# A change to a kernel

A Trainium2 kernel in raw Bass. Each change is traced through the code before it is run; then its result is given, and at the end why.

## The inputs

From the reference program:

~~~python
D_MODEL = 1024
BATCH = 1
SEQ = 512
DEPTH = 2
GRID_W = 64
CTX_LEN = 256
N_MIXERS = 2
EXPAND = 2
D_BRANCH = EXPAND * D_MODEL
FNET_GROUPS = 8
FNET_GROUP_DIM = D_BRANCH // FNET_GROUPS
RET_QK_DIM = 256
RET_HEADS = D_MODEL // RET_QK_DIM
RET_V_DIM = D_BRANCH // RET_HEADS
RET_CHUNK = 128
RET_IN_DIM = 2 * RET_HEADS * RET_QK_DIM + 2 * D_BRANCH
ROPE_BASE = 10000.0
EPS = 1e-6
N_FNET_LAYERS = (DEPTH + 1) // 2
N_RET_LAYERS = DEPTH // 2
kernel_name = 'hybrid_fnet_retention_dit_trunk'
_drawn_inputs = setup_inputs
def setup_inputs(seed: int = 0) -> dict:
    key = jax.random.key(seed)
    ks = jax.random.split(key, 16)
    f32 = jnp.float32
    nrm = lambda k, s: jax.random.normal(k, s, f32)
    return {
        'x': nrm(ks[0], (BATCH, SEQ, D_MODEL)),
        'c': nrm(ks[1], (BATCH, D_MODEL)),
        'ctx': nrm(ks[2], (BATCH, CTX_LEN, D_MODEL)),
        'c_ctx': nrm(ks[3], (D_MODEL,)),
        'norm_g': 1.0 + 0.02 * nrm(ks[4], (DEPTH, D_MODEL)),
        'ada_w': nrm(ks[5], (DEPTH, D_MODEL, 3 * D_MODEL)) * (0.5 * D_MODEL ** -0.5),
        'ada_b': 0.01 * nrm(ks[6], (DEPTH, 3 * D_MODEL)),
        'fnet_w_in': nrm(ks[7], (N_FNET_LAYERS, D_MODEL, 2 * D_BRANCH)) * D_MODEL ** -0.5,
        'fnet_w_out': nrm(ks[8], (N_FNET_LAYERS, D_BRANCH, D_MODEL)) * D_BRANCH ** -0.5,
        'ret_w_in': nrm(ks[9], (N_RET_LAYERS, D_MODEL, RET_IN_DIM)) * D_MODEL ** -0.5,
        'ret_w_out': nrm(ks[10], (N_RET_LAYERS, D_BRANCH, D_MODEL)) * D_BRANCH ** -0.5,
        'ret_decay': (-5.0 - jnp.arange(RET_HEADS, dtype=f32))[None, None, :]
                     + 0.1 * nrm(ks[11], (N_RET_LAYERS, 2, RET_HEADS)),
        'final_g': 1.0 + 0.02 * nrm(ks[12], (D_MODEL,)),
    }
def setup_inputs(seed=0):
    import zlib
    import numpy as np
    out = dict(_drawn_inputs(seed))
    spreads = {}
    factors = {'norm_g': 6.865, 'ada_b': 4.977, 'final_g': 2.888}
    for name, (base, spread) in spreads.items():
        noise = np.random.default_rng([zlib.crc32(name.encode()), seed]).standard_normal(out[name].shape)
        drawn = base * np.exp(spread * noise) if base else spread * noise
        out[name] = __import__('jax').numpy.asarray(drawn.astype(out[name].dtype))
    for name, factor in factors.items():
        out[name] = (out[name] * factor).astype(out[name].dtype)
    return out
~~~

## The kernel

This version passes the check below. Parts that the changes do not touch are left out, as marked.

~~~python
from contextlib import ExitStack
import numpy as np
import concourse.bass as bass
from concourse import mybir
F32 = mybir.dt.float32
F32R = mybir.dt.float32r
I32 = mybir.dt.int32
ALU = mybir.AluOpType
ACT = mybir.ActivationFunctionType
P = 128
D = 1024
KT = D // P
LAT, CTX = 512, 256
TOK = LAT + CTX
TT = TOK // P
DB = 2048
FT = DB // P
GROUPS, GDIM = 8, 256
HEADS, QK, DV = 4, 256, 512
# ... lines 20 to 30 left out
SLOT_Z = SLOT_U + 2 * GROUPS
Z_PER = 6
SLOT_OUT0 = SLOT_Z + Z_PER * GROUPS
SLOT_HEAD = SLOT_OUT0 + 2 * KT
# ... lines 35 to 43 left out
DOTS = 4 * GROUPS
RING_OUT0, RING_HEAD, RING_OUT1 = SLOT_OUT0 - DOTS, SLOT_HEAD - DOTS, SLOT_OUT1 - DOTS
# ... lines 46 to 48 left out
DONE0 = 4
# ... lines 50 to 59 left out
    _, bufs, first, before = PHASES[phase]
# ... lines 61 to 104 left out
def build(nc, x_lat, x_ctx, x_rows, small_in, cond_in, decay_in, stream, tables_in, middle_in,
          middle_w_in, rope_in, out):
    ctx = ExitStack()
    with ctx:
        def sb(name, shape, dt=F32):
            return ctx.enter_context(nc.sbuf_tensor(name, shape, dt))
        def sem(name):
            return ctx.enter_context(nc.semaphore(name))
# ... lines 113 to 117 left out
        gate = sb("gate", [P, FT * TOK])
# ... lines 119 to 125 left out
        mod1 = sb("mod1", [P, 32, 2])
        amul = sb("amul", [P, 2, KT, 2])
        fmul = sb("fmul", [P, KT, 2])
        dc = sb("dc", [P, KT, 2])
        ones = sb("ones", [P, P])
        ident = sb("ident", [P, P])
        eps = sb("eps", [P, 1])
# ... lines 133 to 135 left out
        banks = ctx.enter_context(nc.psum_tensor("banks", [P, 8 * 512], F32))
        def bank(b, n=512, off=0, parts=P):
            return banks[0:parts, 512 * b + off:512 * b + off + n]
        def f32(ap):
            return ap.bitcast(F32)
        def one(ap, i):
            return ap[:, bass.ds(i, 1), :].rearrange("p a n -> p (a n)")
        h_hi = hreg[:, 0:KT * TOK].rearrange("p (k t) -> p k t", k=KT)
        h_lo = hreg[:, KT * TOK:2 * KT * TOK].rearrange("p (k t) -> p k t", k=KT)
        xl, xc = xreg[:, 0:KT * LAT], xreg[:, KT * LAT:KT * TOK]
        TAIL = 8192
        sq_t = gate[:, TAIL:TAIL + 2 * TOK].rearrange("p (b n) -> p b n", b=2)
        cos_t = gate[:, TAIL + 1536:TAIL + 2048]
        sin_t = gate[:, TAIL + 2048:TAIL + 2560]
        acc_t = gate[:, TAIL + 2560:TAIL + 2560 + TOK]
# ... lines 151 to 156 stand in the diff
            return kk if kk < 12 else kk - 12
        cond_rows = gate[:, 9216:9216 + 2 * D].rearrange("p (v n) -> p v n", v=2)
        gate1 = gate[:, 0:FT * LAT].rearrange("p (f t) -> p f t", f=FT)
        x3 = xl.rearrange("p (k t) -> p k t", k=KT)
        xc3 = xc.rearrange("p (k t) -> p k t", k=KT)
        x_tok = gate[:, 0:TT * D].rearrange("p (t n) -> p t n", t=TT)
        folded = gate[:, TT * D:TT * D + 3 * D].rearrange("p (i n) -> p i n", i=3)
        hf = [[hreg[:, (2 * part + kind) * KT * NF:(2 * part + kind + 1) * KT * NF].rearrange(
            "p (k n) -> p k n", k=KT) for kind in range(2)] for part in range(2)]
        hf_pair = [hreg[:, 2 * part * KT * NF:2 * (part + 1) * KT * NF].rearrange(
            "p (i k n) -> p i k n", i=2, k=KT) for part in range(2)]
        diag = gate[:, TT * D + P:TT * D + P + TOK]
        rstd0 = gate[:, TT * D + P + TOK:TT * D + P + 2 * TOK]
# ... lines 170 to 207 left out
        def g0(kk, part):
            r = wreg if kk < 8 else hreg
            o = (kk % 8) * 2 * TOK + part * TOK
            return r[:, o:o + TOK]
# ... lines 212 to 245 left out
        hi_done, split_done, slot_done = sem("hi_done"), sem("split_done"), sem("slot_done")
# ... lines 247 to 265 left out
        x_normed, h_made = sem("x_normed"), sem("h_made")
        hhi_done, hlo_done = sem("h_hi_done"), sem("h_lo_done")
        q_copied, ds_done = sem("q_copied"), sem("ds_done")
        nyq_vec = sem("nyq_vec")
        z_done, gated = sem("z_done"), sem("gated")
        ghi, glo = sem("g_hi_done"), sem("g_lo_done")
        x1_done, sq_done, acc_done = sem("x1_done"), sem("sq_done"), sem("acc_done")
        scaled, sum_sq_done = sem("x_scaled"), sem("sum_sq_done")
# ... lines 274 to 279 stand in the diff
        warm, pool_step = sem("root_table_loaded"), sem("gpsimd_step")
        step, rest_done, ln_done = sem("vector_step"), sem("rest_done"), sem("ln_done")
        turned, summed = sem("turned"), sem("turn_summed")
        qkhi, qklo = sem("qk_hi_done"), sem("qk_lo_done")
        z1_done, vhi, vlo = sem("z1_done"), sem("v_hi_done"), sem("v_lo_done")
        dist_set, expo_done, exp_done = sem("dist_set"), sem("expo_done"), sem("exp_done")
        strip_done = sem("strip_done")
# ... lines 287 to 295 left out
        def _(sp):
# ... lines 297 to 302 left out
            def used(t):
                if START[t] == "P":
                    sp.wait_ge(ada_used, START[:t].count("P") + 1)
                else:
                    sp.wait_ge(early_dot, 2 * START[:t].count("D") + 2)
# ... lines 308 to 355 left out
            for h in range(2):
                c = slice(LAT // 2 * h, LAT // 2 * (h + 1))
                for a, b in ((POOL_TILES, 6), (6, KT)):
                    sp.wait_ge(out_vec, (KT - POOL_TILES) * h + b - POOL_TILES)
                    sp.dma_start(out[a:b].rearrange("m p t -> p m t")[:, :, c],
                                 x3[:, a:b, c]).then_inc(s_out, 16)
                    if h == 0 and b == 6:
                        sp.wait_ge(out_pool, POOL_TILES)
                        sp.dma_start(out[0:POOL_TILES].rearrange("m p t -> p m t")[:, :, c],
                                     tmp_t[:, 0:POOL_TILES, c]).then_inc(s_out, 16)
            sp.wait_ge(s_out, 16 * 6)
        @block.gpsimd
        def _(pool):
            steps = [0]
            def link(instruction):
                steps[0] += 1
                instruction.then_inc(pool_step, 1)
                pool.wait_ge(pool_step, steps[0])
            def decay_first():
# ... lines 375 to 393 left out
                pool.tensor_scalar(d[7], d[3], -1.0, 1.0, ALU.mult, ALU.add).then_inc(rest_done, 1)
# ... lines 395 to 413 left out
            pool.memset(ones[:, :], 1.0).then_inc(ones_set, 1)
            pool.memset(mid_rows_f, 0.0).then_inc(mid_zero, 1)
            pool.memset(ident[:, :], 0.0).then_inc(ident_set, 1)
# ... lines 417 to 431 left out
            def fold_sum(n):
# ... lines 433 to 436 left out
                pool.tensor_tensor(fold[:, n % 2, 0:512], raw[:, buf, 0:512], raw[:, buf, 512:1024],
                                   ALU.add).then_inc(sum_done, 1)
# ... lines 439 to 446 left out
            for part in range(2):
                pool.memset(f32(mid_s[part]), 0.0).then_inc(mid_zero, 1)
# ... lines 449 to 457 left out
            for k in range(KT):
                pool.tensor_tensor(tmp_t[:, k, :], tmp_t[:, k, :], rstd0, ALU.mult).then_inc(x_normed, 1)
# ... lines 460 to 507 left out
            def norm_head(h):
                for i in range(1, 4):
# ... lines 510 to 512 left out
                    pool.tensor_tensor(head_rstd, head_rstd, p_f[:, i % 2, :],
                                       ALU.add).then_inc(oacc, 1)
# ... lines 515 to 519 left out
            def head(h, first):
                if not first:
                    norm_head(h - 1)
                def sums(n):
# ... lines 524 to 526 left out
                    pool.tensor_tensor(turn[2], turn[2], turn[3], ALU.add).then_inc(summed, 1)
# ... lines 528 to 540 left out
            for h in range(2):
                c = slice(LAT // 2 * h, LAT // 2 * (h + 1))
                pool.wait_ge(rstd_done, 3 + h)
# ... lines 544 to 548 left out
        def _(act):
            def hi(phase, n, r, i=0, per=0, halves=(0, 1)):
                buf, landed = raw_at(phase, n)
                act.wait_ge(s_raw[buf], raw_step(phase, per) * i + landed if per else landed)
                for a in halves:
                    c = slice(a * SLOT // 2, (a + 1) * SLOT // 2)
                    act.wait_ge(slot_done, 2 * r + (a + 1 - 4 + DONE0))
                    act.activation(ring[:, n % 2, 0, c], raw[:, buf, c], ACT.Copy).then_inc(hi_done, 1)
            def fold_hi(n):
                t = SLOT_U + n
                for a in range(2):
                    c = slice(a * SLOT // 2, (a + 1) * SLOT // 2)
                    act.wait_ge((sum_done, diff_done)[a], n + 1)
                    act.wait_ge(slot_done, 2 * t + (a + 1 - 4 + DONE0))
                    act.activation(ring[:, n % 2, 0, c], fold[:, n % 2, c], ACT.Copy).then_inc(hi_done, 1)
# ... lines 564 to 567 left out
            act.activation(small[:, 0:1], eps[:, :], ACT.Sqrt).then_inc(warm, 1)
            act.sem_inc(hi_done, 2 * SLOT_U)
            def x_root(t):
# ... lines 571 to 574 left out
                act.activation(tok_rstd[:, t:t + 1], tok_ss[:, t:t + 1], ACT.Sqrt, scale=1.0 / D,
                               bias=eps[:, :]).then_inc(tok_root, 1)
            def x_hi(i):
                for half, src in ((0, folded[:, i, :]), (1, x_tok[:, 2 * i + 1, :])):
                    act.wait_ge(pair_done, 2 * i + half + 1)
                    act.activation(xs[2 * i + half][:, 0, :], src, ACT.Copy).then_inc(xs_hi, 1)
# ... lines 581 to 583 left out
            act.activation(x_tok[:, 0, :], x_tok[:, 0, :], ACT.Copy,
                           scale=tok_rstd[:, 0:1]).then_inc(xa_done, 1)
# ... lines 586 to 591 left out
            act.activation(x_tok[:, 4, :], x_tok[:, 4, :], ACT.Copy,
                           scale=tok_rstd[:, 4:5]).then_inc(xa_done, 1)
# ... lines 594 to 599 left out
            for k in range(KT):
                act.wait_ge(dft_done, k + 1)
                b = 2 * (k % 3)
                src = banks[:, 512 * b:512 * b + 1024].rearrange("p (i n) -> p i n", i=2)
                for v, a, o, n in HF_PARTS:
                    act.activation(hf_pair[0][:, :, k, a:a + n], src[:, :, o:o + n], ACT.Copy,
                                   scale=fmul[:, k, v:v + 1]).then_inc(hf_hi, 1)
# ... lines 607 to 610 left out
            act.activation(feat[0], xreg[:, 0:FEAT_COLS], ACT.Copy).then_inc(feat_hi, 1)
            act.wait_ge(s_mid, 32)
            act.activation(mid_rows, mid_rows_f, ACT.Copy).then_inc(mid_hi, 1)
            act.activation(mid_w[0], mid_w_f, ACT.Copy).then_inc(mid_hi, 1)
            def u_hi(g):
                act.wait_ge(slot_done, 2 * (SLOT_U + 2 * g + 1) + 2 + DONE0)
                if g >= 2:
                    act.wait_ge(f_done, g - 1)
                for kind in range(2):
                    act.activation(u_s[g % 2][0][:, kind, :], bank(2 * (g % 2) + kind, NF),
                                   ACT.Copy).then_inc(u_hi_done, 1)
            def copy_q(g):
                act.wait_ge(f_done, g + 1)
                act.wait_ge(ds_done, 2 * g + 2)
                act.activation(q_f, bank(5, NF), ACT.Copy).then_inc(q_copied, 1)
            act.sem_inc(z_done, 8)
            act.wait_ge(rest_done, 1)
            act.activation(dk[:, 7, :], dk[:, 7, :], ACT.Ln).then_inc(ln_done, 1)
            for g in range(GROUPS):
# ... lines 630 to 639 left out
                if g == 0:
                    act.wait_ge(mid_mm, 1)
                    act.activation(mid_s[0][0:GROUPS, :], bank(7, NF, parts=GROUPS),
                                   ACT.Copy).then_inc(mid_s_hi, 1)
                    act.wait_ge(rstd_row_mm, 1)
                    act.activation(rstd0, banks[:, 4 * 512:4 * 512 + TOK], ACT.Copy).then_inc(rstd_row, 1)
            act.wait_ge(slot_done, 2 * SLOT_Z + DONE0)
            for k in range(KT):
                act.wait_ge(h_made, 2 * k + 2)
                act.activation(h_hi[:, k, :], tmp_t[:, k, :], ACT.Copy).then_inc(hhi_done, 1)
# ... lines 650 to 654 left out
            def g_hi(kk):
                act.wait_ge(gated, 8 * (kk // 2) + 8)
                act.activation(g0(kk, 0), gate0[:, gate0_at(kk), :], ACT.Copy).then_inc(ghi, 1)
            def gates(jj, q, split=None, first=False, last=False):
                j = 2 * jj + q
                if split is not None:
                    act.wait_ge(gated, 8 * split + 8)
                    for half in range(2):
                        act.activation(g0_hi_at(2 * split + half), one(gate0, 2 * split + half),
                                       ACT.Copy).then_inc(ghi, 1)
# ... lines 665 to 672 left out
                for half in range(2):
                    for a, b, src in ((0, LAT, bank(3 * q + half)),
                                      (LAT, TOK, bank(7 if first else 3 * q + 2, CTX, CTX * half))):
                        kk = 2 * j + half if split is not None else gate0_at(2 * j + half)
                        act.activation(one(gate0[:, :, a:b], kk), src, ACT.Silu).then_inc(z_done, 1)
            gates(0, 0, first=True)
            gates(0, 1)
            with act.Fori(1, 3) as jj:
                gates(jj, 0, 2 * jj - 2)
                gates(jj, 1, 2 * jj - 1)
            gates(3, 0)
            gates(3, 1, last=True)
            for kk in range(8, 14):
                g_hi(kk)
            hi("out0", 2, RING_OUT0 + 2)
            hi("out0", 3, RING_OUT0 + 3)
            g_hi(14)
# ... lines 690 to 702 stand in the diff
            x1_tile(1, 1)
            with act.Fori(1, 3) as jj:
                for q in range(2):
                    hi("out0", 4 + 2 * q + 2 - 4, 4 * jj + (RING_OUT0 + 2 * q + 2), jj, 4)
                    hi("out0", 4 + 2 * q + 3 - 4, 4 * jj + (RING_OUT0 + 2 * q + 3), jj, 4)
                    x1_tile(2 * jj + q, q)
            hi("out0", 14, RING_OUT0 + 14)
# ... lines 710 to 722 stand in the diff
                else:
# ... lines 724 to 735 stand in the diff
                    if i == 3:
                        act.wait_ge(oacc, 3 * h + 1)
                    dst = head_rstd if i == 0 else p_f[:, i % 2, :]
                    act.activation(dst, bank(2 + i), ACT.Square).then_inc(osq, 1)
            def o_root(h):
                act.wait_ge(oss, h + 1)
                act.activation(head_rstd, bank(6), ACT.Sqrt, scale=1.0 / DV,
                               bias=eps[:, :]).then_inc(oroot, 1)
            def g1_hi(kk):
# ... lines 745 to 748 left out
                act.activation(g1(kk, 0), gate1[:, kk, :], ACT.Copy).then_inc(ghi, 1)
            def head(h, first=False, last=False):
                def used(s):
                    if last and s + 2 >= HEAD_PER:
                        hi("out1", s + 2 - HEAD_PER, RING_OUT1 + s + 2 - HEAD_PER)
                    else:
                        hi("head", s + 2, HEAD_PER * h + (RING_HEAD + s + 2), h, HEAD_PER)
                def turned_hi(n, dst):
                    for i in range(2):
                        act.wait_ge(summed, 4 * h + 2 * n + i + 1)
                        act.activation(dst[:, i, 0:LAT], turn[2 * i],
                                       ACT.Copy).then_inc(qkhi, 1)
                def silu(i, b):
                    act.activation(one(gate1, 4 * h + i), bank(b), ACT.Silu).then_inc(z1_done, 1)
                used(0)
# ... lines 764 to 769 stand in the diff
                silu(0, 7)
                silu(1, 6)
                used(4)
                used(5)
                act.activation(k_s[0][:, 0, LAT:TOK], bank(3, CTX), ACT.Copy).then_inc(qkhi, 1)
                act.activation(k_s[0][:, 1, LAT:TOK], bank(5, CTX), ACT.Copy).then_inc(qkhi, 1)
                turned_hi(1, k_s[0])
                used(6)
                silu(2, 7)
                used(7)
                act.wait_ge(expo_done, 5 * h + 2)
# ... lines 781 to 787 left out
                for t in range(TT):
                    act.activation(v_s[0][:, t, :], bank(V_BANK[t]), ACT.Copy).then_inc(vhi, 1)
                if last:
                    act.wait_ge(ogated, 12)
                for t in range(TT):
# ... lines 793 to 798 left out
                    act.activation(p_s[0][:, t % 2, :], p_f[:, t % 2, :],
                                   ACT.Copy).then_inc(phi, 1)
# ... lines 801 to 809 left out
            act.activation(dk[:, 1, 0:1], eps[:, :], ACT.Sqrt).then_inc(warm, 1)
# ... lines 811 to 820 left out
            def x2_sq(m, q):
                act.wait_ge(x1_done, m + (2 * KT + 1 + 4))
                act.wait_ge(acc_done, m + (2 * KT + 4))
                act.activation(sq_t[:, q, 0:LAT], one(x3, m), ACT.Square).then_inc(sq_done, 1)
# ... lines 825 to 834 left out
            for m in range(POOL_TILES):
                act.activation(tmp_t[:, m, 0:LAT], x3[:, m, :], ACT.Copy,
                               scale=g_final[:, m:m + 1]).then_inc(gained, 1)
            act.activation(dk[:, 1, 0:1], eps[:, :], ACT.Sqrt).then_inc(warm, 1)
            act.wait_ge(acc_done, 7 + (2 * KT + 4))
            for h in range(2):
                c = slice(LAT // 2 * h, LAT // 2 * (h + 1))
                act.wait_ge(x2_half, h + 1)
                act.activation(sq_t[:, 1, c], x3[:, KT - 1, c], ACT.Square).then_inc(sq_half, 1)
                act.wait_ge(sum_sq_done, 3 + h)
                src = bank(0, 2) if h == 0 else banks[:, 6 * 512:8 * 512].rearrange(
                    "p (b n) -> p b n", b=2)[:, :, 0]
                act.activation(tok_rms[:, 2 * h:2 * h + 2], src, ACT.Sqrt, scale=1.0 / D,
                               bias=eps[:, :]).then_inc(end_root, 1)
                act.wait_ge(rows_spread, 2 * h + 2)
                act.activation(rstd_t[:, c], bank(3 + 2 * h, LAT // 2), ACT.Copy).then_inc(rstd_done, 1)
            c = slice(LAT // 2, LAT)
            act.wait_ge(out_pool, 2 * POOL_TILES)
            act.dma_start(out[0:POOL_TILES].rearrange("m p t -> p m t")[:, :, c],
                          tmp_t[:, 0:POOL_TILES, c]).then_inc(s_out, 16)
        @block.vector
        def _(dve):
            steps = [0]
            def link(instruction):
                steps[0] += 1
                instruction.then_inc(step, 1)
                dve.wait_ge(step, steps[0])
            def lo(phase, n, r, halves=(0, 1)):
                buf = raw_at(phase, n)[0]
                for a in halves:
                    c = slice(a * SLOT // 2, (a + 1) * SLOT // 2)
                    dve.wait_ge(hi_done, 2 * r + (a + 1))
                    dve.tensor_tensor(ring[:, n % 2, 1, c], raw[:, buf, c],
                                      f32(ring[:, n % 2, 0, c]), ALU.subtract).then_inc(split_done, 1)
# ... lines 869 to 886 left out
            def ada_dot(n, part, used, i=0, per=0):
                buf, landed = raw_at("z", n)
                dve.wait_ge(s_raw[buf], raw_step("z", per) * i + landed if per else landed)
                for v in range(2):
                    dve.wait_ge(split_done, 2 * used + (v + SPLIT0))
                    dve.tensor_tensor_reduce(out=dot_out, in0=raw[:, buf, :], in1=cond_rows[:, v, :],
                                             scale=1.0, scalar=0.0, op0=ALU.mult, op1=ALU.add,
                                             accum_out=dots[:, part, v:v + 1]).then_inc(split_done, 1)
# ... lines 895 to 905 left out
            def multiplier(layer, scale):
                g = g_norm[layer].unsqueeze(2).to_broadcast([P, KT, 2])
                link(dve.tensor_scalar(scale, scale, 1.0, 0.0, ALU.add, ALU.add))
                dve.tensor_tensor(amul[:, layer, :, :], scale, g, ALU.mult).then_inc(mods, 1)
            dve.sem_inc(split_done, 2 * SLOT_U + SPLIT0)
            dve.sem_inc(ds_done, 2)
            dve.sem_inc(x1_done, 4)
            dve.sem_inc(acc_done, 3)
            dve.memset(eps[:, :], EPS).then_inc(eps_set, 1)
            dve.memset(mod_t[:, :, :], 0.0).then_inc(mod_zero, 1)
            def x_rstd(t):
                dve.wait_ge(tok_root, t + 1)
                dve.reciprocal(tok_rstd[:, t:t + 1], tok_rstd[:, t:t + 1]).then_inc(tok_rstd_done, 1)
            def x_fold(i):
# ... lines 920 to 930 left out
                dve.scalar_tensor_tensor(out=folded[:, i, :], in0=b, scalar=r, in1=a, op0=ALU.mult,
                                         op1=ALU.add).then_inc(pair_done, 1)
# ... lines 933 to 940 left out
            def early(t):
                src, s_landed, landed = ada_slot(t)
# ... lines 943 to 945 left out
                for v in range(2):
                    dve.wait_ge(early_dot, 2 * d + v)
                    dve.tensor_tensor_reduce(out=dot_out, in0=src, in1=cond_rows[:, v, :],
                                             scale=1.0, scalar=0.0, op0=ALU.mult, op1=ALU.add,
# ... lines 950 to 969 left out
            def transform_lo(k):
                dve.wait_ge(hf_hi, 2 * k + 2)
                b = 2 * (k % 3)
                src = banks[:, 512 * b:512 * b + 1024].rearrange("p (i n) -> p i n", i=2)
                dve.tensor_copy(dc[:, k, :], src[:, 0, 0:NB + 1:NB]).then_inc(row_shift, 1)
# ... lines 975 to 1012 left out
            dve.reciprocal(dk[:, 4, :], dk[:, 4, :]).then_inc(rest_done, 1)
# ... lines 1014 to 1051 left out
            for k in range(KT):
                dve.wait_ge(hhi_done, k + 1)
                dve.tensor_tensor(h_lo[:, k, :], tmp_t[:, k, :], f32(h_hi[:, k, :]),
                                  ALU.subtract).then_inc(hlo_done, 1)
# ... lines 1056 to 1060 left out
            def gates(jj, q, split=None, first=False, last=False):
# ... lines 1062 to 1069 left out
                if first:
                    sum_diff(GROUPS - 1)
                    dve.wait_ge(f_done, GROUPS)
                    dve.tensor_copy(nyq_p, bank(6, NF, parts=GROUPS)).then_inc(nyq_vec, 1)
# ... lines 1074 to 1106 left out
            columns(mod1[:, :, :], 16, 4 * KT, ((0, KT, bias0[:, 16:24]), (KT, 4 * KT, bias1)))
            multiplier(1, mod1[:, 2 * KT:3 * KT, :])
            g_lo(14)
            g_lo(15)
            lo("out0", 4, RING_OUT0 + 4)
            lo("out0", 5, RING_OUT0 + 5)
            dve.wait_ge(glo, FT)
            dve.memset(acc_t, 0.0).then_inc(acc_done, 1)
            dve.wait_ge(s_xl2, 16)
            dve.wait_ge(s_xc2, 16)
            def x1_tile(m, banks_lc, used):
                dve.wait_ge(slot_done, 2 * used + (2 + DONE0))
                for v, x in enumerate((x3, xc3)):
# ... lines 1120 to 1131 stand in the diff
                x1_squares(m, m)
            with dve.Fori(1, 3) as jj:
                for q in range(2):
                    lo("out0", 2 * q + 2, 4 * jj + (RING_OUT0 + 2 * q + 2))
                    lo("out0", 2 * q + 3, 4 * jj + (RING_OUT0 + 2 * q + 3))
# ... lines 1137 to 1158 stand in the diff
                dve.scalar_tensor_tensor(out=h_lo[:, k, a:b], in0=tmp_t[:, k, a:b],
                                         scalar=mod1[:, 8 + k, v:v + 1], in1=f32(h_hi[:, k, a:b]),
                                         op0=ALU.add, op1=ALU.subtract).then_inc(hlo_done, 1)
# ... lines 1162 to 1174 stand in the diff
            def o_norm(h, first, end):
                dve.wait_ge(orstd, h + 1)
                for i in range(first, end):
                    if i >= 2:
                        dve.wait_ge(ogated, 4 * h + i - 1)
                    dve.tensor_tensor(p_f[:, i % 2, :], bank(2 + i), head_rstd,
                                      ALU.mult).then_inc(onorm, 1)
            def last_products():
                dve.wait_ge(z1_done, 4 * HEADS)
                for i in range(4):
                    dve.wait_ge(osq, 4 * (HEADS - 1) + i + 1)
                    g = gate1[:, FT - 4 + i, :]
                    dve.tensor_tensor(g, bank(2 + i), g, ALU.mult).then_inc(onorm, 1)
            def last_norm():
                dve.wait_ge(orstd, HEADS)
                for i in (1, 3):
                    dve.wait_ge(onorm, FT - 3 + i)
                    g = gate1[:, FT - 4 + i, :]
                    dve.tensor_tensor(g, g, head_rstd, ALU.mult).then_inc(vec_gated, 1)
            def g1_lo(kk):
                dve.wait_ge(ghi, FT + kk + 1)
                dve.tensor_tensor(g1(kk, 1), gate1[:, kk, :], f32(g1(kk, 0)),
                                  ALU.subtract).then_inc(glo, 1)
            def head(h, first=False, last=False):
                lf, nlb = dk[:, 9, bass.ds(h, 1)], dk[:, 8, bass.ds(h + 4, 1)]
                def used(s):
                    if last and s + 2 >= HEAD_PER:
                        lo("out1", s + 2 - HEAD_PER, RING_OUT1 + s + 2 - HEAD_PER)
                    else:
                        lo("head", s + 2, HEAD_PER * h + (RING_HEAD + s + 2))
                def turns(n, a, b):
                    for dst, src, w in ((0, a, cos_t), (1, b, sin_t), (2, a, sin_t), (3, b, cos_t)):
                        dve.tensor_tensor(turn[dst], bank(src), w, ALU.mult).then_inc(turned, 1)
                def part_lo(n, dst, src):
                    dve.wait_ge(qkhi, 6 * h + n)
                    dve.tensor_tensor(dst[1], src, f32(dst[0]), ALU.subtract).then_inc(qklo, 1)
                def both(t, i, a, b):
                    return t[0][:, i, a:b], t[1][:, i, a:b]
                used(0)
                if not first:
# ... lines 1215 to 1221 stand in the diff
                if not first:
                    o_norm(h - 1, 2, 4)
                used(2)
                used(3)
                used(4)
                used(5)
                part_lo(3, both(k_s, 0, LAT, TOK), bank(3, CTX))
                dve.wait_ge(qklo, 6 * h + 2)
                turns(1, 2, 4)
                part_lo(4, both(k_s, 1, LAT, TOK), bank(5, CTX))
# ... lines 1232 to 1241 left out
                dve.tensor_tensor(strip_ctx, strip_ctx, dexp[:, 0:640],
                                  ALU.add).then_inc(strip_done, 1)
# ... lines 1244 to 1247 left out
                dve.tensor_tensor(strip_lat, strip_lat, dexp, ALU.add).then_inc(expo_done, 1)
                used(8)
                dve.wait_ge(exp_done, 3 * h + 3)
                dve.scalar_tensor_tensor(out=strip_lat, in0=dist[:, 0:896], scalar=0.0, in1=strip_lat,
                                         op0=ALU.is_equal, op1=ALU.add).then_inc(strip_done, 1)
# ... lines 1253 to 1300 left out
            dve.wait_ge(ogated, FT - 2)
            dve.wait_ge(vec_gated, 2)
            dve.memset(acc_t[:, 0:LAT], 0.0).then_inc(acc_done, 1)
            def x2_tile(m, b, used):
                dve.wait_ge(slot_done, 2 * used + (2 + DONE0))
                dve.scalar_tensor_tensor(out=one(x3, m), in0=bank(b),
                                         scalar=one(mod1[:, :, 0:1], m + 24), in1=one(x3, m),
                                         op0=ALU.mult, op1=ALU.add).then_inc(x1_done, 1)
            def x2_squares(m, q):
                dve.wait_ge(sq_done, m + (2 * KT + 1))
                dve.wait_ge(acc_done, m + (2 * KT + 5))
                dve.tensor_tensor(acc_t[:, 0:LAT], acc_t[:, 0:LAT], sq_t[:, q, 0:LAT],
                                  ALU.add).then_inc(acc_done, 1)
# ... lines 1314 to 1329 left out
            def last_x2(h):
                c = half(h)
                dve.scalar_tensor_tensor(out=x3[:, KT - 1, c], in0=bank((6, 4)[h], LAT // 2),
                                         scalar=mod1[:, 24 + KT - 1, 0:1], in1=x3[:, KT - 1, c],
                                         op0=ALU.mult, op1=ALU.add).then_inc(x2_half, 1)
# ... lines 1335 to 1351 left out
            dve.wait_ge(acc_done, KT - 1 + (2 * KT + 5))
            dve.tensor_tensor(acc_t[:, half(0)], acc_t[:, half(0)], sq_t[:, 1, half(0)],
                              ALU.add).then_inc(acc_half, 1)
            dve.wait_ge(glo, 2 * FT)
# ... lines 1356 to 1358 left out
            dve.wait_ge(slot_done, 2 * RING_END + DONE0)
# ... lines 1360 to 1367 left out
        def _(pe):
            def mm3(out, left, right, start, stop):
                pe.matmul(out, left[0], right[0], start=start, stop=False)
                pe.matmul(out, left[0], right[1], start=False, stop=False)
                return pe.matmul(out, left[1], right[0], start=False, stop=stop)
            def split(t, half):
                pe.wait_ge(split_done, 2 * t + (half + 1 + SPLIT0))
            def part_of(par, col, n=P):
                return tuple(ring[:, par, part, col:col + n] for part in range(2))
            def h_part(k, a, b):
                return h_hi[:, k, a:b], h_lo[:, k, a:b]
            def project(par, t, chunks):
                for half in range(2):
# ... lines 1381 to 1384 left out
                    last.then_inc(slot_done, 1)
            def group_ends(shared, i, tile):
                return (not shared or i == 0 or tile == 0), (not shared or i == 0 or tile == 1)
            def project_pair(t, chunks, ready=None, between=None, shared=False, apart=1):
                for k in range(KT):
                    if k % 2 == 0:
                        split(t + k // 4 * apart, k // 2 % 2)
                    if ready is not None:
                        pe.wait_ge(hlo_done, ready + k + 1)
# ... lines 1394 to 1398 left out
                    if k % 2:
                        last.then_inc(slot_done, 1)
                    if k == KT // 2 and between is not None:
                        between()
            def both_chunks(lat, ctx_out):
                return (0, LAT, lat), (LAT, TOK, ctx_out)
            def ada_tile(t, o):
                src, s_landed, landed = ada_slot(t)
# ... lines 1407 to 1439 left out
            pe.sem_inc(slot_done, 2 * SLOT_U + DONE0)
# ... lines 1441 to 1451 left out
            def project_u(g):
                if g >= 2:
                    pe.wait_ge(u_lo_done, 2 * g - 2)
                for s in range(2):
                    if g == 0:
                        pe.wait_ge(shift_done, s + 1)
                    for kind in range(2):
# ... lines 1459 to 1464 left out
                        last.then_inc(slot_done, 1)
# ... lines 1466 to 1506 left out
            def gates(jj, q, first=False):
# ... lines 1508 to 1511 left out
                project_pair(t, [both_chunks(bank(lat[i]), bank(ctx_out, CTX, CTX * i))
                                 for i in range(2)], 0 if first else None,
                             between=(lambda: features(GROUPS - 1)) if first else None,
# ... lines 1515 to 1522 left out
            def out_pair(t, chunks, g, ready, between=None, shared=False):
                for kk in range(FT):
# ... lines 1525 to 1533 left out
                    if kk % 2:
                        last.then_inc(slot_done, 1)
                    if kk == 3 and between is not None:
                        between()
            def out_tile(t, chunks, g):
                for kk in range(FT):
                    if kk % 4 == 0:
                        split(t + kk // 8, kk // 4 % 2)
                    for a, b, o in chunks:
                        last = mm3(o, part_of(kk // 8, P * (kk % 8)),
                                   (g(kk, 0)[:, a:b], g(kk, 1)[:, a:b]), kk == 0, kk == FT - 1)
                    if kk % 4 == 3:
                        last.then_inc(slot_done, 1)
            pe.wait_ge(z_done, 4 * GROUPS + 4)
            out_pair(SLOT_OUT0, [both_chunks(bank(i), bank(2, CTX, CTX * i)) for i in range(2)],
                     g0, 0, shared=True)
# ... lines 1550 to 1565 stand in the diff
            def head(h, first=False):
                at = lambda s: HEAD_PER * h + (SLOT_HEAD + s)
                def lat(s, b):
                    project(s % 2, at(s), ((0, LAT, bank(b)),))
# ... lines 1570 to 1577 stand in the diff
                    pe.wait_ge(pf_done, 6 * h)
                    lat_pair(0, 0, 1, between=lambda: o_sum(h - 1))
                    pe.wait_ge(oroot, h)
                lat_pair(2, 7, 6)
                if first:
                    pe.wait_ge(hlo_done, 3 * KT)
                else:
                    pe.wait_ge(onorm, 4 * h)
                project_pair(at(4), [both_chunks(bank(2), bank(3, CTX)),
                                     both_chunks(bank(4), bank(5, CTX))])
# ... lines 1588 to 1591 left out
                for s in range(7, 11):
                    for i in range(2):
# ... lines 1594 to 1598 left out
                        last.then_inc(slot_done, 1)
# ... lines 1600 to 1628 left out
            with pe.Fori(1, HEADS) as h:
                head(h)
# ... lines 1631 to 1633 left out
            out_pair(SLOT_OUT1, [((0, LAT, bank(i)),) for i in range(2)], g1, FT,
                     between=lambda: o_sum(HEADS - 1))
            pe.wait_ge(oroot, HEADS)
            for q in range(2):
                out_tile(SLOT_OUT1 + 4 + 2 * q, ((0, LAT, bank(7 - q)),), g1)
            with pe.Fori(2, 3) as jj:
                for q in range(2):
                    pe.wait_ge(x1_done, 2 * jj + (q + 2 * KT + 3))
                    out_tile(4 * jj + (SLOT_OUT1 + 2 * q), ((0, LAT, bank(7 - q)),), g1)
# ... lines 1643 to 1653 stand in the diff
                    for t in range(2):
                        last = pe.matmul(out[:, P * t:P * t + P], ones[:, :], spread[:, 2 * h + t, :],
                                         start=True, stop=True)
                    last.then_inc(rows_spread, 1)
            t, squares7 = SLOT_OUT1 + 14, sq_t[:, 1, 0:LAT]
            for h, o in enumerate((bank(6, LAT // 2), bank(4, LAT // 2))):
                for kk in range(FT):
                    if h == 0 and kk % 4 == 0:
                        split(t + kk // 8, kk // 4 % 2)
                    c = slice(LAT // 2 * h, LAT // 2 * (h + 1))
                    last = mm3(o, part_of(kk // 8, P * (kk % 8)), (g1(kk, 0)[:, c], g1(kk, 1)[:, c]),
                               kk == 0, kk == FT - 1)
                    if h == 1 and kk % 4 == 3:
                        last.then_inc(slot_done, 1)
                    if h == 1 and kk == 5:
# ... lines 1669 to 1671 left out
                        last.then_inc(sum_sq_done, 1)
# ... lines 1673 to 1679 left out
            token_sum(bank(7, 1), 3, (acc_t, squares7)).then_inc(sum_sq_done, 1)
# ... lines 1681 to 1686 left out
def pairs(w, rows, cols):
    part = w[rows][:, cols]
# ... lines 1689 to 1696 left out
        first = fnet_in[:, GDIM * g:GDIM * g + P]
# ... lines 1698 to 1702 left out
        layer, first = c // 6, 512 * (c % 6)
# ... lines 1704 to 1708 left out
        slots.append(mtile(ada_w[0], cols) if START[t] == "P" else ada_w[0][:, cols].T)
# ... lines 1710 to 1780 left out
~~~

## The check

Each version is built for the chip and then run in the instruction-level simulator with its race detector on. The run must end, and the outputs must be finite and agree with the reference within bounds. A version can fail by a data race, a semaphore race, a deadlock, NaN or inf, wrong values, a read of memory that it has not written, or a refusal by the build. The simulator fills memory that was never written with NaN and refuses most reads of bytes that still belong to an earlier tile. The race detector takes semaphore waits and drains, with what follows from them, as order. Queue order serves between TensorE's matmuls and transposes, except in the row-tile case below; on another engine it does not order a compute instruction's write after an earlier compute instruction's read, whatever the distance. It also counts as data races, when nothing orders them, two engines on one PSUM bank and 32-partition quadrant, reads included; two matmuls from different row tiles of one tiling mode into one bank and quadrant; and two Pool instructions in which different Q7 cores both read or both write the same 16 partitions, the cores being counted from each operand's start partition. A wait on an engine's compute instruction covers its earlier compute instructions. Most reads of SBUF or PSUM bytes last written under another tensor's name are refused, padding included.

## Change 1, to the kernel above

~~~diff
--- before.py
+++ after.py
@@ -151,6 +151,7 @@
         rstd_t = gate[:, TAIL + 3328:TAIL + 3328 + TOK]
         spread = gate[:, 6144:6144 + LAT].rearrange("p (t n) -> p t n", t=4)
         tok_rms = small[:, 0:4]
+        last_sq = sq_t[:, 1, 0:LAT]
         tmp_t = gate[:, 0:KT * TOK].rearrange("p (k t) -> p k t", k=KT)
         gate0 = gate[:, :].rearrange("p (f t) -> p f t", f=FT)
         def gate0_at(kk):
@@ -274,6 +275,7 @@
         root_done, rstd_done = sem("root_done"), sem("rstd_done")
         spread_done, rows_spread = sem("spread_done"), sem("rows_spread")
         last_half, end_root = sem("last_tile_half"), sem("end_root")
+        last_lat, lat_spread, lat_rows = sem("last_tile_latents"), sem("lat_spread"), sem("lat_rows")
         x2_half, sq_half, acc_half = sem("x2_half"), sem("sq_half"), sem("acc_half")
         t_vec, t_pool = sem("t_vec"), sem("t_pool")
         vec_gated = sem("o_gated_by_vector")
@@ -690,13 +692,16 @@
             g_hi(15)
             hi("out0", 4, RING_OUT0 + 4)
             hi("out0", 5, RING_OUT0 + 5)
+            def x1_part(m, q, v):
+                a, b, x = ((0, LAT, x3), (LAT, TOK, xc3))[v]
+                act.wait_ge(x1_done, 2 * m + (v + 1 + 4))
+                act.wait_ge(acc_done, 2 * m + (v + 1))
+                act.activation(sq_t[:, q, a:b], one(x, m), ACT.Square).then_inc(sq_done, 1)
+                act.activation(one(tmp_t[:, :, a:b], m), one(x, m), ACT.Copy,
+                               scale=one(amul[:, 1, :, v:v + 1], m)).then_inc(scaled, 1)
             def x1_tile(m, q):
-                for v, (a, b, x) in enumerate(((0, LAT, x3), (LAT, TOK, xc3))):
-                    act.wait_ge(x1_done, 2 * m + (v + 1 + 4))
-                    act.wait_ge(acc_done, 2 * m + (v + 1))
-                    act.activation(sq_t[:, q, a:b], one(x, m), ACT.Square).then_inc(sq_done, 1)
-                    act.activation(one(tmp_t[:, :, a:b], m), one(x, m), ACT.Copy,
-                                   scale=one(amul[:, 1, :, v:v + 1], m)).then_inc(scaled, 1)
+                x1_part(m, q, 0)
+                x1_part(m, q, 1)
             act.wait_ge(mods, 2)
             act.wait_ge(glo, FT)
             x1_tile(0, 0)
@@ -710,13 +715,13 @@
             hi("out0", 15, RING_OUT0 + 15)
             x1_tile(6, 0)
             act.activation(dk[:, 1, 0:1], eps[:, :], ACT.Sqrt).then_inc(warm, 1)
+            x1_part(KT - 1, 1, 0)
+            act.wait_ge(sum_sq_done, 1)
+            act.activation(tok_rms, bank(0, 4), ACT.Sqrt, scale=1.0 / D,
+                           bias=eps[:, :]).then_inc(root_done, 1)
             hi("head", 0, RING_HEAD)
-            hi("head", 1, RING_HEAD + 1)
-            x1_tile(7, 1)
-            def root(n, a, b):
-                act.wait_ge(sum_sq_done, n + 1)
-                act.activation(rstd_t[:, a:b], banks[:, a:b], ACT.Sqrt, scale=1.0 / D,
-                               bias=eps[:, :]).then_inc(root_done, 1)
+            act.wait_ge(lat_rows, 2)
+            act.activation(rstd_t[:, 0:LAT], bank(7), ACT.Copy).then_inc(rstd_done, 1)
             def h1_hi(k, v, a, b):
                 if v == 0 and k not in (2, 5):
                     act.wait_ge(t_vec, [0, 1, 3, 4, 6, 7].index(k) + 1)
@@ -724,12 +729,15 @@
                     act.wait_ge(t_pool, (2, 5).index(k) + 1 if v == 0 else k + 3)
                 act.activation(h_hi[:, k, a:b], tmp_t[:, k, a:b], ACT.Identity,
                                bias=mod1[:, 8 + k, v:v + 1]).then_inc(hhi_done, 1)
-            root(0, 0, LAT)
-            root(1, LAT, TOK)
             for k in range(KT):
                 h1_hi(k, 0, 0, LAT)
-            for k in range(KT):
-                h1_hi(k, 1, LAT, TOK)
+                if k == 1:
+                    hi("head", 1, RING_HEAD + 1)
+                    x1_part(KT - 1, 1, 1)
+                if k == KT - 2:
+                    act.wait_ge(sum_sq_done, 2)
+                    act.activation(rstd_t[:, LAT:TOK], bank(5, CTX), ACT.Sqrt, scale=1.0 / D,
+                                   bias=eps[:, :]).then_inc(root_done, 1)
             def o_squares(h):
                 for i in range(4):
                     act.wait_ge(pv_done, 6 * h + 6)
@@ -764,6 +772,9 @@
                 if not first:
                     o_root(h - 1)
                 used(1)
+                if first:
+                    for k in range(KT):
+                        h1_hi(k, 1, LAT, TOK)
                 turned_hi(0, q_s[0])
                 used(2)
                 used(3)
@@ -1120,12 +1131,15 @@
                     dve.scalar_tensor_tensor(out=one(x, m), in0=banks_lc[v],
                                              scalar=one(mod1[:, :, v:v + 1], m), in1=one(x, m),
                                              op0=ALU.mult, op1=ALU.add).then_inc(x1_done, 1)
+            def x1_square(m, q, v):
+                a, b = ((0, LAT), (LAT, TOK))[v]
+                dve.wait_ge(sq_done, 2 * m + (v + 1))
+                dve.wait_ge(acc_done, 2 * m + (v + 3))
+                dve.tensor_tensor(acc_t[:, a:b], acc_t[:, a:b], sq_t[:, q, a:b],
+                                  ALU.add).then_inc(acc_done, 1)
             def x1_squares(m, q):
-                for v, (a, b) in enumerate(((0, LAT), (LAT, TOK))):
-                    dve.wait_ge(sq_done, 2 * m + (v + 1))
-                    dve.wait_ge(acc_done, 2 * m + (v + 3))
-                    dve.tensor_tensor(acc_t[:, a:b], acc_t[:, a:b], sq_t[:, q, a:b],
-                                      ALU.add).then_inc(acc_done, 1)
+                x1_square(m, q, 0)
+                x1_square(m, q, 1)
             for m in range(2):
                 x1_tile(m, (bank(m), bank(2, CTX, CTX * m)), RING_OUT0 + 3)
             for m in range(2):
@@ -1137,22 +1151,30 @@
                     x1_tile(2 * jj + q, (bank(3 + 2 * q), bank(4 + 2 * q, CTX)),
                             4 * jj + (RING_OUT0 + 2 * q + 1))
                     x1_squares(2 * jj + q, q)
-            for q in range(2):
-                if q == 0:
-                    lo("out0", 14, RING_OUT0 + 14)
-                    lo("out0", 15, RING_OUT0 + 15)
-                else:
-                    lo("head", 0, RING_HEAD)
-                x1_tile(6 + q, (bank(3 + 2 * q), bank(4 + 2 * q, CTX)), RING_OUT0 + 13 + 2 * q)
-                x1_squares(6 + q, q)
-            lo("head", 1, RING_HEAD + 1)
+            lo("out0", 14, RING_OUT0 + 14)
+            lo("out0", 15, RING_OUT0 + 15)
+            x1_tile(6, (bank(3), bank(4, CTX)), RING_OUT0 + 13)
+            x1_squares(6, 0)
+            def last_x1(v):
+                x, src = ((x3, bank(5)), (xc3, bank(6, CTX)))[v]
+                dve.scalar_tensor_tensor(out=x[:, KT - 1, :], in0=src, scalar=mod1[:, KT - 1, v:v + 1],
+                                         in1=x[:, KT - 1, :], op0=ALU.mult,
+                                         op1=ALU.add).then_inc(x1_done, 1)
+            dve.wait_ge(last_lat, 1)
+            last_x1(0)
+            dve.wait_ge(acc_done, 2 * KT + 2)
+            dve.sem_inc(acc_done, 1)
             dve.wait_ge(root_done, 1)
-            dve.reciprocal(rstd_t[:, 0:LAT], rstd_t[:, 0:LAT]).then_inc(rstd_done, 1)
-            dve.wait_ge(rstd_done, 1)
+            link(dve.reciprocal(tok_rms, tok_rms))
+            dve.tensor_tensor(spread, ident[:, :].unsqueeze(1).to_broadcast([P, 4, P]),
+                              tok_rms.unsqueeze(2).to_broadcast([P, 4, P]),
+                              ALU.mult).then_inc(lat_spread, 1)
+            lo("head", 0, RING_HEAD)
+            dve.wait_ge(lat_rows, 1)
             def h1_norm(k):
                 if k < KT and k not in (2, 5):
                     dve.wait_ge(scaled, 2 * k + 1)
-                    dve.tensor_tensor(tmp_t[:, k, 0:LAT], tmp_t[:, k, 0:LAT], rstd_t[:, 0:LAT],
+                    dve.tensor_tensor(tmp_t[:, k, 0:LAT], tmp_t[:, k, 0:LAT], bank(2),
                                       ALU.mult).then_inc(t_vec, 1)
             def h1_low(k, v, a, b):
                 dve.wait_ge(hhi_done, KT * (v + 1) + k + 1)
@@ -1162,13 +1184,17 @@
             h1_norm(0)
             h1_norm(1)
             for k in range(KT):
-                if k == 1:
-                    dve.wait_ge(root_done, 2)
-                    dve.reciprocal(rstd_t[:, LAT:TOK], rstd_t[:, LAT:TOK]).then_inc(rstd_done, 1)
                 h1_norm(k + 2)
                 h1_low(k, 0, 0, LAT)
-            for k in range(KT):
-                h1_low(k, 1, LAT, TOK)
+                if k == 1:
+                    dve.wait_ge(slot_done, 2 * (RING_OUT0 + 15) + (2 + DONE0))
+                    last_x1(1)
+                if k == 2:
+                    lo("head", 1, RING_HEAD + 1)
+                if k == 3:
+                    x1_square(KT - 1, 1, 1)
+            dve.wait_ge(root_done, 2)
+            dve.reciprocal(rstd_t[:, LAT:TOK], rstd_t[:, LAT:TOK]).then_inc(rstd_done, 1)
             def o_rstd(h):
                 dve.wait_ge(oroot, h + 1)
                 dve.reciprocal(head_rstd, head_rstd).then_inc(orstd, 1)
@@ -1215,7 +1241,10 @@
                     o_rstd(h - 1)
                 used(1)
                 turns(0, 0, 1)
-                if not first:
+                if first:
+                    for k in range(KT):
+                        h1_low(k, 1, LAT, TOK)
+                else:
                     o_norm(h - 1, 0, 2)
                 part_lo(1, both(q_s, 0, 0, LAT), turn[0])
                 part_lo(2, both(q_s, 1, 0, LAT), turn[2])
@@ -1550,16 +1579,47 @@
             pe.wait_ge(z_done, 4 * GROUPS + 8)
             for q in range(2):
                 out_tile(SLOT_OUT0 + 4 + 2 * q, both_chunks(bank(3 + 2 * q), bank(4 + 2 * q, CTX)), g0)
-            with pe.Fori(2, 4) as jj:
+            with pe.Fori(2, 3) as jj:
                 for q in range(2):
                     pe.wait_ge(x1_done, 4 * jj + (2 * q + 2))
                     out_tile(4 * jj + (SLOT_OUT0 + 2 * q),
                              both_chunks(bank(3 + 2 * q), bank(4 + 2 * q, CTX)), g0)
-            pe.wait_ge(acc_done, 2 * KT + 3)
-            pe.matmul(bank(0), ones[:, :], acc_t[:, 0:LAT], start=True, stop=True).then_inc(sum_sq_done, 1)
-            pe.wait_ge(acc_done, 2 * KT + 4)
-            pe.matmul(bank(1, CTX), ones[:, :], acc_t[:, LAT:TOK], start=True,
-                      stop=True).then_inc(sum_sq_done, 1)
+            pe.wait_ge(x1_done, 4 * 3 + 2)
+            out_tile(SLOT_OUT0 + 12, both_chunks(bank(3), bank(4, CTX)), g0)
+            pe.wait_ge(x1_done, 4 * 3 + 4)
+            def token_sum(o, t, parts):
+                for part in parts:
+                    last = pe.matmul(o, part[:, P * t:P * t + P], ones[:, 0:1],
+                                     start=part is parts[0], stop=part is parts[-1])
+                return last
+            t = SLOT_OUT0 + 14
+            for a, b, o in both_chunks(bank(5), bank(6, CTX)):
+                for kk in range(FT):
+                    if a == 0 and kk % 4 == 0:
+                        split(t + kk // 8, kk // 4 % 2)
+                    last = mm3(o, part_of(kk // 8, P * (kk % 8)), (g0(kk, 0)[:, a:b], g0(kk, 1)[:, a:b]),
+                               kk == 0, kk == FT - 1)
+                    if a and kk % 4 == 3:
+                        last.then_inc(slot_done, 1)
+                    if a and kk == 4:
+                        pe.wait_ge(acc_done, 2 * KT + 1)
+                        pe.wait_ge(sq_done, 2 * KT - 1)
+                        for i in range(4):
+                            last = token_sum(bank(0, 1, i), i, (acc_t, last_sq))
+                        last.then_inc(sum_sq_done, 1)
+                    if a and kk == 10:
+                        pe.wait_ge(lat_spread, 1)
+                        for out in (bank(2), bank(7)):
+                            for i in range(4):
+                                last = pe.matmul(out[:, P * i:P * i + P], ones[:, :], spread[:, i, :],
+                                                 start=True, stop=True)
+                            last.then_inc(lat_rows, 1)
+                if a == 0:
+                    last.then_inc(last_lat, 1)
+            def ctx_sum():
+                pe.wait_ge(acc_done, 2 * KT + 4)
+                pe.matmul(bank(5, CTX), ones[:, :], acc_t[:, LAT:TOK], start=True,
+                          stop=True).then_inc(sum_sq_done, 1)
             def o_sum(h):
                 pe.wait_ge(oacc, 3 * h + 3)
                 pe.matmul(bank(6), ones[:, :], head_rstd, start=True, stop=True).then_inc(oss, 1)
@@ -1570,8 +1630,9 @@
                 def lat_pair(s, b0, b1, ready=None, between=None):
                     project_pair(at(s), [((0, LAT, bank(b0)),), ((0, LAT, bank(b1)),)], ready, between)
                 if first:
-                    pe.wait_ge(root_done, 2)
-                    lat_pair(0, 0, 1, KT)
+                    pe.wait_ge(root_done, 1)
+                    lat_pair(0, 0, 1, KT, between=ctx_sum)
+                    pe.wait_ge(rstd_done, 1)
                 else:
                     pe.wait_ge(vlo, 6 * h)
                     pe.wait_ge(z1_done, 4 * h)
@@ -1643,11 +1704,6 @@
             pe.wait_ge(x1_done, 2 * 3 + (2 * KT + 3))
             out_tile(SLOT_OUT1 + 12, ((0, LAT, bank(7)),), g1)
             pe.wait_ge(x1_done, 2 * 3 + (1 + 2 * KT + 3))
-            def token_sum(o, t, parts):
-                for part in parts:
-                    last = pe.matmul(o, part[:, P * t:P * t + P], ones[:, 0:1],
-                                     start=part is parts[0], stop=part is parts[-1])
-                return last
             def token_rows(h):
                 pe.wait_ge(spread_done, h + 1)
                 for out in (bank(1 + h), bank(3 + 2 * h)):
~~~

### Trace

1. Hunks in order.
 - `last_sq` names `sq_t[:, 1, 0:LAT]`; semaphores `last_lat`, `lat_spread`, `lat_rows` are new.
 - ACT: `x1_tile` becomes two `x1_part`. Tile 7's latents are split from its context. The latent root goes to `tok_rms` from `bank(0, 4)`, `rstd_t[:, 0:LAT]` is copied from bank 7, and the context root reads bank 5.
 - ACT head: the context `h1_hi` loop moves after `used(1)` of the first head.
 - DVE: `x1_square`, `last_x1`, a `sem_inc` of `acc_done`, the spread product, and `h1_norm` reading bank 2. The context `h1_low` loop moves after `turns(0, 0, 1)`.
 - PE: tile 7 runs in two passes, with token sums in bank 0, rows in banks 2 and 7, and `ctx_sum` in bank 5. Head waits are changed. `token_sum` is moved.

2. `x1_done`: 4 from `sem_inc`, 14 from tiles 0 to 6, so 18; `last_x1(0)` gives 19 and `last_x1(1)` gives 20. ACT's waits for m=7 are 14+0+5=19 and 14+1+5=20. PE waits 10 and 12 in the one trip jj=2, then 14 and 16. Tile 4 needs tile 2 done (4+6=10), and tile 7 needs tile 5 done (4+12=16). These agree.

3. `acc_done`: 3, the memset gives 4, and fourteen squares give 18. `dve.wait_ge(acc_done, 2 * KT + 2)` is 18, the increment gives 19, and `x1_square(7, 1, 1)` gives 20. PE waits 17 (tile 6 latents) and 20 for `ctx_sum`. The omitted latent addition is supplied by `last_sq`, guarded by `sq_done` 15. Could the bare increment meet someone's wait early? No printed wait asks for 19, and 20 needs the real addition. Later totals are unchanged.

4. `rstd_done` now rises on ACT (1) and DVE (2). Could DVE's come first? DVE waits `root_done` 2, set by an ACT instruction after the copy, so the order holds. `sum_sq_done` and `root_done` still total 2.

5. Does the two-pass tile deadlock? The latent pass needs slots 14 and 15 split, which DVE does before `last_lat`. The context pass at kk=4 needs `sq_done` 15, which ACT gives after `last_x1(0)`. At kk=10 it needs `lat_spread`, which needs only `root_done` 1. ACT's `hi("head", 0)` needs the increments at kk=3 and 7, and `hi("head", 1)` those at 11 and 15. DVE at k=1 waits for slot 15 and then gives x1_done 20. ACT at k=6 waits `sum_sq_done` 2. PE reaches `ctx_sum` after k=4 of the pair, needing `hlo_done` 13 and acc_done 20 from DVE's k=4 and k=3. All are earlier than ACT's blocked point, so nothing cycles.

6. Banks. Bank 0 is rewritten after `root_done` 1. Bank 7 is rewritten after `rstd_done` 1. Bank 6, read by `last_x1(1)`, is covered by acc_done 20 in `ctx_sum`. Banks 2 and 5 are rewritten after `hlo_done` 24, which follows `h1_norm` and the wait for ACT's context root. Four one-column sums share bank 0; each group ends before the next starts. By the Trainium skill's PSUM page a new start clears written-bits, not data, so finished columns survive.

7. hreg: `h_hi` and `h_lo` latents are written while PE still reads `g0(kk >= 8)`. Both layouts are blocks of 768: `g0(8, 0)` is 0:768 and `h_hi[0]` latents are 0:512. The context pass reads only 512:768 of each block, and `last_lat` covers the latent reads. This overlap is harmless.

8. `spread` is gate 6144:6656, past `tmp_t` (0:6144), and `gate0` was read before `glo` FT. ACT waited that before tile 0, and DVE waits it too. The `link` covers the reciprocal before the product.

9. Next, the moved context loop. Before, DVE finished all `h1_low(k, 1, LAT, TOK)` before `turns(0, 0, 1)`. Now the order is `used(0)`, `used(1)`, `turns(0, 0, 1)`, then eight `h1_low` reading `tmp_t[:, k, 512:768]`, then the `part_lo` calls and `used(2)`. Who overwrites `tmp_t`? `gate1 = gate[:, 0:FT * LAT]` starts at the same column 0 as `tmp_t`. ACT's `silu(1, 6)` at h=0 writes `gate1` tile 1, columns 512:1024. DVE's `h1_low(0, 1, LAT, TOK)` reads `tmp_t` tile 0, columns 512:768. These are the same bytes on all partitions.

10. Which waits does ACT make before `silu(1, 6)`?
 - Context `h1_hi` waits `t_pool`, from Pool's normalising, which precedes the DVE read.
 - `turned_hi(0, ...)` waits `summed` 1 and 2. Those follow DVE's `turned` increments, which formerly came after the context `h1_low` loop and now come before it.
 - `used(2)` and `used(3)` are `hi` of head slots 4 and 5, needing `slot_done` of slots 2 and 3. PE's `lat_pair(2, 7, 6)` needs the splits of slots 2 and 3, made by DVE's `used(0)` and `used(1)`, before `turns`. Its other wait, `rstd_done` 1, is earlier still.
 - `s_raw` for slot 5: the SP lines for it are omitted. With at least two raw buffers, a refill could depend on slot 3's split at the latest, again before the loop.
 - `silu` has no wait of its own.
 PE's `hlo_done` 24 comes only before slot 4's matmuls, after the pair whose results the two `silu` calls read.

11. So nothing printed orders ACT's write of 512:1024 after DVE's read of 512:768. Could ACT's own `h1_hi` order it? No: DVE's `h1_low` waits on `hhi_done`, so it follows ACT, while ACT waits for no later `hlo_done`. The omitted Pool lines around `sums` could only add order if they waited on `hlo_done` or on something after it; nothing printed suggests that. `silu(0, 7)` writes 0:512, latent columns of tile 0, whose low parts precede `turns`; that one is covered through `summed`.

12. Weighing: counts, banks, the early h writes and progress all close. What remains is the lost order between the context `h1_low` reads and `silu(1, 6)`, since the signal that used to cover them now fires earlier. The race detector works from order rather than luck, so the forecast is a data race in the first head, with the unseen Pool and SP lines as the only reserve.

Verdict before the run: it fails with a data race (chance of passing: 17 in 100).

### Result

The version failed with a data race.

~~~text
RaceCondition: Single-core race (core 0)
WRITE(gate) without proper synchronization with prior op READ(gate) which is DVE instruction #465, but this WRITE is only synchronized with DVE instructions through #464.
Prior Instruction I-3530 : DVE TensorScalarPtr wait:S[h_hi_done]>=17 out=[dt.float32r@hreg_set+6656:[[12352, 128], [1, 256]]] in=[dt.float32@gate_set+512:[[12288, 128], [1, 256]], dt.float32@mod1_set+17:[[64, 128], [1, 1]], dt.float32@hreg_set+512:[[12352, 128], [1, 256]]] op0=AluOpType.add reverse0=False op1=AluOpType.subtract reverse1=False apply_transpose=False is_tensor_scalar_addr=False is_scalar_tensor_tensor=True is_tensor_tensor_scan=False negate_second_output=False  update:S[h_lo_done]++1
Current Instruction I-1765 : ACT Activation out=[dt.float32@gate_set+512:[[12288, 128], [1, 512]]] in=[dt.float32@banks_set+3072:[[4096, 128], [1, 512]], 0, 1, 0] func=ActivationFunctionType.Silu  update:S[z1_done]++1
~~~

## Trying a fix

Steps 9 to 11 found it: DVE #465 is `h1_low(0, 1, LAT, TOK)`, reading gate from 512; the racing ACT write is `silu(1, 6)`, ordered only through #464. ACT needs `hlo_done` 24, from all eight context low parts, before that write; the moved loops can stay.

~~~diff
--- before.py
+++ after.py
@@ -780,4 +780,6 @@
                 used(3)
                 silu(0, 7)
+                if first:
+                    act.wait_ge(hlo_done, 3 * KT)
                 silu(1, 6)
                 used(4)
~~~

Count 24 comes only after all context low parts, which follow ACT's own context reads, so this and the later `silu` writes in the first head are ordered. DVE's loop needs only `hhi_done`, which ACT has already given, so no cycle appears. No count changes. The reserve is a left-out Pool or SP write that relied on the old position of the loop, or a fault behind this one. Chance of passing: 82 in 100.

The patched version passed the check.

The run confirms that the added wait removes the reported race and hides no second one in the simulator; the patched version was not run on a chip. It cures the fault with a real order, but orders more than that write needs. "ACT needs `hlo_done` 24" is too strong: 17 covers columns 512:768. The patch gives up overlap of `silu(1, 6)` with the low parts of tiles 1 to 7; no other printed place needs mending.

## Why change 1 failed

The check's rule decides: semaphore waits, with what follows from them, give order across engines. Before the change the context loop stood ahead of the head, so `turned`, then `summed`, carried it to ACT. Later `silu` writes have cover without the patch: the `hi` of `used(4)` needs slot 4 used, and PE starts that slot only after `hlo_done` 24. The Trainium skill's architecture page calls unsynchronised access to the same memory a real hazard, so a chip could compute `h_lo` from overwritten gate values.

The trace in hindsight. The forecast was right, by the reported pair. Steps 9 to 11 decided it. Steps 10 and 11 kept a reserve for left-out SP and Pool lines ("nothing printed suggests that"); the message settles that doubt, since it finds the write unordered after the read. The patched version passed with just the added wait, which supports the counts, banks and progress of steps 2 to 8 in the simulator.

To carry over. When a loop of reads moves past an instruction whose semaphore other engines wait on, find which later writes to the same bytes relied on that semaphore, including writes under another view such as `gate1` over `tmp_t`, and check that some wait still covers the moved reads.
